# A change to a kernel

A Trainium2 kernel in raw Bass. Each change is traced through the code before it is run; then its result is given, and at the end why.

## The inputs

From the reference program:

~~~python
D_MODEL = 2048
BATCH = 1
SEQ = 256
DEPTH = 2
N_MIXERS = 2
N_A = (DEPTH + N_MIXERS - 1) // N_MIXERS
N_B = DEPTH // N_MIXERS
EPS = 1e-6
ROPE_THETA = 10000.0
A_HEADS = 16
A_HEAD_DIM = D_MODEL // A_HEADS
A_Q_WIDTH = A_HEADS * A_HEAD_DIM
IDX_HEADS = 16
IDX_DIM = 64
TOPK_MAX = 256
Q_BLOCK = 128
A_OFF_K = A_Q_WIDTH
A_OFF_V = A_OFF_K + A_HEAD_DIM
A_OFF_QI = A_OFF_V + A_HEAD_DIM
A_OFF_KI = A_OFF_QI + IDX_HEADS * IDX_DIM
A_OFF_WI = A_OFF_KI + IDX_DIM
A_IN = A_OFF_WI + IDX_HEADS
B_HEADS = 8
B_V_DIM = D_MODEL // B_HEADS
B_QK_DIM = B_V_DIM // 2
CHUNK = 64
B_OFF_K = B_HEADS * B_QK_DIM
B_OFF_V = 2 * B_HEADS * B_QK_DIM
B_OFF_O = B_OFF_V + B_HEADS * B_V_DIM
B_OFF_G = B_OFF_O + B_HEADS * B_V_DIM
B_IN = B_OFF_G + 2 * B_HEADS
M_INIT = -1e30
D_FF = 5632
CONV_WIDTH = 3
kernel_name = "hybrid_dsa_mlstm_convffn"
_drawn_inputs = setup_inputs
def setup_inputs(seed: int = 0) -> dict:
    key = jax.random.key(seed)
    ks = jax.random.split(key, 20)
    def nrm(k, shape, scale):
        return jax.random.normal(k, shape, jnp.float32) * scale
    x = nrm(ks[0], (BATCH, SEQ, D_MODEL), 1.0)
    a_norm = 1.0 + nrm(ks[1], (N_A, D_MODEL), 0.02)
    a_w_in = nrm(ks[2], (N_A, D_MODEL, A_IN), D_MODEL ** -0.5)
    a_q_gain = 1.0 + nrm(ks[3], (N_A, A_HEAD_DIM), 0.02)
    a_k_gain = 1.0 + nrm(ks[4], (N_A, A_HEAD_DIM), 0.02)
    a_idx_k_gain = 1.0 + nrm(ks[5], (N_A, IDX_DIM), 0.02)
    a_w_out = nrm(ks[6], (N_A, A_Q_WIDTH, D_MODEL), A_Q_WIDTH ** -0.5)
    b_norm = 1.0 + nrm(ks[7], (N_B, D_MODEL), 0.02)
    b_w_in = nrm(ks[8], (N_B, D_MODEL, B_IN), D_MODEL ** -0.5)
    b_gate_bias = jnp.concatenate([nrm(ks[9], (N_B, B_HEADS), 0.1),
                                   3.0 + nrm(ks[10], (N_B, B_HEADS), 0.1)], axis=-1)
    b_head_norm = 1.0 + nrm(ks[11], (N_B, B_HEADS * B_V_DIM), 0.02)
    b_w_out = nrm(ks[12], (N_B, B_HEADS * B_V_DIM, D_MODEL), (B_HEADS * B_V_DIM) ** -0.5)
    f_norm = 1.0 + nrm(ks[13], (DEPTH, D_MODEL), 0.02)
    f_w_up = nrm(ks[14], (DEPTH, D_MODEL, 2 * D_FF), D_MODEL ** -0.5)
    f_conv_w = nrm(ks[15], (DEPTH, CONV_WIDTH, D_FF), CONV_WIDTH ** -0.5)
    f_conv_b = nrm(ks[16], (DEPTH, D_FF), 0.02)
    f_w_down = nrm(ks[17], (DEPTH, D_FF, D_MODEL), D_FF ** -0.5)
    return {"x": x, "a_norm": a_norm, "a_w_in": a_w_in, "a_q_gain": a_q_gain,
            "a_k_gain": a_k_gain, "a_idx_k_gain": a_idx_k_gain, "a_w_out": a_w_out,
            "b_norm": b_norm, "b_w_in": b_w_in, "b_gate_bias": b_gate_bias,
            "b_head_norm": b_head_norm, "b_w_out": b_w_out,
            "f_norm": f_norm, "f_w_up": f_w_up, "f_conv_w": f_conv_w,
            "f_conv_b": f_conv_b, "f_w_down": f_w_down}
def setup_inputs(seed=0):
    import zlib
    import numpy as np
    out = dict(_drawn_inputs(seed))
    spreads = {}
    factors = {'a_q_gain': 8.0, 'a_k_gain': 8.0, 'b_norm': 2.98, 'b_head_norm': 6.492, 'f_conv_b': 3.277}
    for name, (base, spread) in spreads.items():
        noise = np.random.default_rng([zlib.crc32(name.encode()), seed]).standard_normal(out[name].shape)
        drawn = base * np.exp(spread * noise) if base else spread * noise
        out[name] = __import__('jax').numpy.asarray(drawn.astype(out[name].dtype))
    for name, factor in factors.items():
        out[name] = (out[name] * factor).astype(out[name].dtype)
    return out
~~~

## The kernel

This version passes the check below. Parts that the changes do not touch are left out, as marked.

~~~python
from contextlib import ExitStack
import concourse.bass as bass
from concourse import mybir
ALU = mybir.AluOpType
ACT = mybir.ActivationFunctionType
F32 = mybir.dt.float32
F32R = mybir.dt.float32r
AX_X = mybir.AxisListType.X
P = 128
D = 2048
T = 256
KT = D // P
NT = D // P
EPS = 1e-6
FF = 5632
HALF = FF // P // 2
QRT = HALF // 2
A_HEADS = 16
IDX_HEADS = 16
IDX_SCALE = IDX_HEADS ** -0.5 * 64 ** -0.5
N_KEEP = 64
B_HEADS = 8
LAYERS = 2
A_N = 4 + IDX_HEADS // 2 + A_HEADS
N_QI = IDX_HEADS // 2
U_KI, U_WI, U_QI = 0, 1, 2
U_K, U_V, U_Q = U_QI + N_QI, U_QI + N_QI + 1, U_QI + N_QI + 2
KEYS = (U_KI, U_K)
UP_N = 2 * HALF
DN_N = 2 * NT
B_N = 1 + 6 * B_HEADS
FFN_N = 2 * (UP_N + DN_N)
U_A = 0
U_OA = U_A + A_N
U_F0 = U_OA + NT
U_B = U_F0 + FFN_N
U_OB = U_B + B_N
U_F1 = U_OB + NT
U_F = [U_F0, U_F1]
X_A = 0
X_OA = X_A + KT
X_F0 = X_OA + A_HEADS
X_B = X_F0 + NT + 2 * HALF
X_OB = X_B + NT
X_F1 = X_OB + NT
X_F = [X_F0, X_F1]
C_F0 = A_N
C_B = C_F0 + 2 * UP_N
C_F1 = C_B + B_N
C_F = [C_F0, C_F1]
PIECES = [(0, 4, 1), (4, 8, 1), (8, 12, 1), (12, 16, 1)]
PIECES_DN = [(0, 4, 1), (4, 8, 1), (8, QRT, 2)]
DEFERRED = {(u + n, p): u * 4 + at for u in (U_OA, U_OB)
            for at, (n, p) in enumerate(((0, 0), (0, 1), (0, 2), (1, 0), (1, 1), (1, 2), (0, 3), (1, 3)), 1)}
def multiplied(U, p=3):
    return DEFERRED.get((U, p), U * 4 + p + 1) if isinstance(U, int) else U * 4 + (p + 1)
MASKED = -3.0e38
PICKED = -3.39e38
PICKED_TEST = -3.38e38
NEG = -1e30
ROT, LOG, TRN, VAL = 4, 5, 6, 7
class Index:
    def __init__(self, turn, mult, add):
        self.turn, self.mult, self.add = turn, mult, add
    def __add__(self, n):
        return Index(self.turn, self.mult, self.add + n)
    def __sub__(self, n):
        return Index(self.turn, self.mult, self.add - n)
    def __mul__(self, n):
        return Index(self.turn, self.mult * n, self.add * n)
    def __floordiv__(self, n):
        assert self.mult % n == 0
        return Index(self.turn, self.mult // n, self.add // n)
    __radd__, __rmul__ = __add__, __mul__
    def value(self):
        scaled = self.turn * self.mult if self.mult > 1 else self.turn
        return scaled + self.add if self.add else scaled
def num(n):
    return n if isinstance(n, int) else n.value()
def exists(n, count):
    return not isinstance(n, int) or 0 <= n < count
def early(n, first):
    return isinstance(n, int) and n < first
def tile(t, n):
    return t[:, n, :] if isinstance(n, int) else t[:, bass.ds(num(n), 1), :].rearrange("p n t -> p (n t)")
def part(t, n, w):
    if isinstance(n, int):
        return t[:, n, w, :]
    return t[:, bass.ds(num(n), 1), w, :].rearrange("p n t -> p (n t)")
def scalar(t, n, *more):
    if isinstance(n, int):
        n = slice(n, n + 1)
    else:
        n = bass.ds(num(n), 1)
    if more:
        return t[:, n, more[0]:more[0] + 1].rearrange("p n m -> p (n m)")
    return t[:, n]
class Count:
    def __init__(self, eng, sem):
        self.eng, self.sem, self.done, self.shift = eng, sem, 0, 0
    def step(self, ins):
        self.done += 1
        ins.then_inc(self.sem, 1)
    def wait(self, but=0):
        self.eng.wait_ge(self.sem, num(self.shift + (self.done - but)))
    def enter(self, turn, per):
        self.first, self.per, self.shift = self.done, per, Index(turn, per, 0)
    def leave(self, turns):
        assert self.done - self.first == self.per, f"{self.done - self.first} steps in the loop, not {self.per}"
        self.done, self.shift = self.first + turns * self.per, 0
def loop(eng, start, stop, size, step, count=None, per=0):
    turns = (stop - start) // size
    assert turns * size == stop - start
    with eng.Fori(0, turns) as turn:
        if count:
            count.enter(turn, per)
        for j in range(size):
            step(Index(turn, size, start + j), start + j)
    if count:
        count.leave(turns)
def build(nc, xT, a_units, a_out, b_units, b_out, f_up, f_down, consts, tables, cols, norms, conv,
          gate_bias, out):
    with ExitStack() as ctx:
        def sb(name, shape, dt=F32):
            return ctx.enter_context(nc.sbuf_tensor(name, shape, dt))
        def sem(name):
            return ctx.enter_context(nc.semaphore(name))
        hT = sb("hT", [P, NT, T])
        xs = sb("xs", [P, KT, 2, T], F32R)
        mid = sb("mid", [P, HALF, 2, T], F32R)
# ... lines 131 to 143 left out
        ysq = sb("ysq", [P, 2, T])
        qT = sb("qT", [P, 2, T])
# ... lines 146 to 149 left out
        sm = sb("sm", [P, 2, 8, 2])
        scr = sb("scr", [P, 24 * T])
        ident, ones = (con[:, n * P:(n + 1) * P] for n in range(2))
        def scratch(first, size):
            return scr[:, first * T:first * T + size]
        trig = scratch(0, 4 * T).rearrange("p (n t) -> p n t", n=4)
        tab = scratch(4, 6 * T).rearrange("p (n t) -> p n t", n=6)
        CQ, SQ, CK, SK, CKI, SKI = (tab[:, n, :] for n in range(6))
        kT = scratch(10, T)
# ... lines 159 to 162 left out
        mbias = scr[:, 15 * T + 3 * P:18 * T]
        lg = scratch(18, 3 * P)
        pT = scr[:, 18 * T + 3 * P:21 * T]
        pp = scratch(21, 6 * P).rearrange("p (n t) -> p n t", n=2)
        QBLK = ((0, P), (P, 3 * P))
        wiN = sb("wiN", [P, 2, IDX_HEADS])
        mx8 = sb("mx8", [P, 2, 8])
# ... lines 170 to 180 left out
        mstore = nc.dram_tensor("mstore", (B_HEADS, 2 * T), F32, kind="Internal").ap()
        bank = ctx.enter_context(nc.psum_tensor("bank", [P, 8, 2 * T], F32))
# ... lines 183 to 193 left out
        s_xhi = sem("x_hi_ready")
# ... lines 195 to 208 left out
        s_y = sem("projection_ready")
        s_vy = sem("v_wi_ready")
        s_sq = sem("projection_squared")
        s_turn = sem("projection_turned")
        s_ss = sem("projection_square_sum")
        s_kx = sem("key_mean_ready")
        s_kr = sem("key_guess_ready")
        s_kT = sem("key_ready")
        s_nat = sem("natural_ready")
        s_natc = sem("natural_copied")
        s_qi = sem("index_query_ready")
        s_isc = sem("index_products")
        s_rl = sem("index_relu")
# ... lines 222 to 225 left out
        s_ms = sem("query_mean_ready")
        s_qT = sem("query_ready")
        s_r0 = sem("query_guess_ready")
        s_log = sem("logits_ready")
        s_nb = sem("softmax_bias_ready")
        s_ex = sem("exp_ready")
        s_pn = sem("probs_ready")
        s_pt = sem("probs_transposed")
        s_ptc = sem("probs_copied")
        s_o = sem("attention_out")
# ... lines 236 to 263 left out
        def _(sp):
            def load(src, U, k, width=KT * P):
                if not early(U, 4):
                    sp.wait_ge(s_lo, num((U - 3) * 4))
                sp.dma_start(raw[:, k % 4, 0:width], src).then_inc(s_raw[k % 4], 16)
# ... lines 269 to 281 left out
            def stream(src, U0, n, width=KT * P, first=0):
                odd = (n - first) % 4
                for j in range(first, first + odd):
                    load(src[j], U0 + j, U0 + j, width)
                first += odd
                loop(sp, first, n, 4, lambda i, k: load(
                    src[bass.ds(num(i), 1)].rearrange("a p n -> (a p) n"), U0 + i, U0 + k, width))
            stream(a_units, U_A, A_N, first=4)
            stream(a_out, U_OA, NT)
            for layer in range(LAYERS):
                for half in range(2):
                    U = U_F[layer] + half * (UP_N + DN_N)
# ... lines 294 to 304 left out
        def _(pool):
            c = Count(pool, s_pool)
            def clear():
                c.step(nc.gpsimd.memset(acc[:], 0.0))
                c.wait()
            def add_square(n):
                c.step(nc.gpsimd.tensor_tensor(sqp[:], tile(hT, n), tile(hT, n), ALU.mult))
                c.wait()
                c.step(nc.gpsimd.tensor_tensor(acc[:], acc[:], sqp[:], ALU.add))
                c.wait()
            def sum_squares(norm):
                pool.wait_ge(s_nsum, num(norm))
                clear()
                def one(n, k):
                    pool.wait_ge(s_h, num((norm - 1) * NT + 1 + n))
                    add_square(n)
                loop(pool, 0, NT, 4, one, c, 8)
                c.step(nc.gpsimd.tensor_copy(sqp[:, 0:1], acc[:, 0:1]))
                c.wait()
                nc.gpsimd.tensor_copy(sqp[:, 1:2], acc[:, 1:2]).then_inc(s_acc, 1)
# ... lines 325 to 359 left out
            def turn_query(h, k):
                free = (s_kT, 2) if early(h, 1) else (s_qi, N_QI) if early(h, 2) else (s_qT, num(h - 1))
                turn(h + (N_QI + 2), k, P, SQ, free)
# ... lines 363 to 383 left out
            def add_head_squares(g):
                pool.wait_ge(s_bsq, g + 1)
                if g:
                    pool.wait_ge(s_bss, g)
                nc.gpsimd.tensor_tensor(sqp[:], ysq[:, 0, :], ysq[:, 1, :], ALU.add).then_inc(s_bsa, 1)
            for h in range(B_HEADS):
                if h:
# ... lines 391 to 401 left out
        def _(act):
            c = Count(act, s_act)
            def split(U, k, pieces=PIECES):
# ... lines 405 to 408 left out
                for p, (a, z, inc) in enumerate(pieces):
# ... lines 410 to 414 left out
                    nc.scalar.activation(whi[:, k % 2, a * P:z * P], raw[:, k % 4, a * P:z * P],
                                         ACT.Copy).then_inc(s_hi, inc)
            def copy_cross(U, k, i, C):
                act.wait_ge(s_mm, num(multiplied(U)))
                if not early(i, 2):
                    act.wait_ge(s_evac, num(U - 1))
                nc.scalar.activation(cross[:, C % 2, :], bank[:, k % 4, T:2 * T],
                                     ACT.Copy).then_inc(s_cross, 1)
            def x_hi(n, norm, sem, value):
                act.wait_ge(sem, num(value))
                nc.scalar.activation(part(xs, n, 0), tile(hT, n), ACT.Copy,
                                     scale=scalar(nrm[:, norm, :], n)).then_inc(s_xhi, 1)
            def guess(dst, tmp, src, done):
                c.step(nc.scalar.activation(tmp, src, ACT.Ln))
                c.wait()
                nc.scalar.activation(dst, tmp, ACT.Exp, scale=-0.5).then_inc(done, 1)
            def norm_guess(norm):
                act.wait_ge(s_nx, num(norm + 1))
                guess(kb[:, 0, :], hn[:, 1, :], hn[:, 0, :], s_nr)
            def a_step(i, k):
                if i == 3:
                    norm_guess(0)
                if exists(i - 2, A_N):
                    copy_cross(i - 2 + U_A, k - 2 + U_A, i - 2, k - 2)
                for n, U in enumerate(KEYS):
                    late = 1 - n
                    if i == U + 2 + late:
                        act.wait_ge(s_y, num((1, N_QI + 2)[n]))
                        nc.scalar.activation(ysq[:, n, :], y[:, 0, :], ACT.Square).then_inc(s_sq, 1)
                    if i == U + 4 + late:
                        act.wait_ge(s_kx, num(n + 1))
                        guess(kb[:, n, :], ysq[:, n, :], hn[:, n, :], s_kr)
                if i == U_WI + 3:
                    act.wait_ge(s_nat, 1)
                    nc.scalar.activation(
                        wiN[:], bank[:, VAL, T:T + 2 * IDX_HEADS].rearrange("p (s d) -> p s d", s=2),
                        ACT.Copy).then_inc(s_natc, 1)
                if i == U_V + 3:
                    act.wait_ge(s_nat, 2)
                    nc.scalar.activation(vN[:], bank[:, VAL, 0:T].rearrange("p (s d) -> p s d", s=2),
                                         ACT.Copy).then_inc(s_natc, 1)
                if isinstance(i, int) and 0 <= i - U_QI - 4 < N_QI:
                    t = i - U_QI - 4
                    for m in range(2):
                        act.wait_ge(s_isc, num(2 * t + m + 1))
                        if t and m == 0:
                            act.wait_ge(s_icomb, num(t))
                        nc.scalar.activation(big[:, m, :], bank[:, LOG + m, 0:3 * P],
                                             ACT.Relu).then_inc(s_rl, 1)
                h, j = i - 14, k - 14
                if exists(h, A_HEADS):
                    act.wait_ge(s_y, num(h + 11))
                    nc.scalar.activation(ysq[:, j % 2, :], y[:, j % 2, :], ACT.Square).then_inc(s_sq, 1)
                if exists(h - 1, A_HEADS):
                    act.wait_ge(s_ms, num(h))
                    m = sm[:, (j - 1) % 2]
                    guess(m[:, 2, :], m[:, 1, :], m[:, 0, :], s_r0)
                if exists(h - 5, A_HEADS):
                    act.wait_ge(s_o, num(h - 4))
                    nc.scalar.activation(part(mid, h - 5, 0), bank[:, VAL, 0:T], ACT.Copy).then_inc(s_xhi, 1)
                if exists(h - 4, A_HEADS):
                    act.wait_ge(s_pt, num(h - 3))
                    nc.scalar.activation(pT[:], bank[:, TRN, 0:3 * P], ACT.Copy).then_inc(s_ptc, 1)
                if exists(h - 2, A_HEADS):
                    act.wait_ge(s_nb, num(h - 1))
                    if not early(h - 2, 2):
                        act.wait_ge(s_pt, num(h - 3))
                    m = sm[:, j % 2]
                    for q, (a, z) in enumerate(QBLK):
                        nc.scalar.activation(pp[:, j % 2, a:z], lg[:, a:z], ACT.Exp, bias=m[:, 4, q:q + 1],
                                             scale=m[:, 3, q:q + 1],
                                             accum_out=m[:, 5, q:q + 1]).then_inc(s_ex, 1)
            def out_step(i, k, layer):
                if exists(i - 3, NT):
                    x_hi(i - 3, 2 * layer + 1, s_h, 2 * layer * NT + (i - 2))
            def up_step(i, k, layer, half):
                U0, C0 = U_F[layer] + half * (UP_N + DN_N), C_F[layer] + half * UP_N
                tiles = (2 * layer + half) * HALF
                if exists(i - 2, UP_N):
                    copy_cross(U0 + i - 2, U0 + k - 2, i - 2, C0 + k - 2)
                if k % 2 == 1:
                    f = (i - 3) // 2
# ... lines 497 to 501 left out
                else:
                    f = (i - 4) // 2
                    if exists(f, HALF):
                        act.wait_ge(s_fh, num(tiles + 1 + f))
                        nc.scalar.activation(part(mid, f, 0), fv[:, 1, :], ACT.Copy).then_inc(s_xhi, 1)
            def down_step(i, k, layer, half):
                if half and k % 2 == 0 and layer < LAYERS - 1:
                    n = (i - 4) // 2
                    if exists(n, NT):
                        x_hi(n, 2 * layer + 2, s_h, (2 * layer + 1) * NT + 1 + n)
            def b_step(i, k):
                if exists(i - 2, B_N):
                    copy_cross(U_B + i - 2, U_B + k - 2, i - 2, C_B + k - 2)
                if i == 2:
                    act.wait_ge(s_gd, 1)
                    c.step(nc.scalar.activation(ysq[0:B_HEADS, 1, :], ysq[0:B_HEADS, 0, :], ACT.Exp, scale=-1.0))
                    c.wait()
                    nc.scalar.activation(big[0:B_HEADS, 0, 0:T], ysq[0:B_HEADS, 1, :], ACT.Ln,
                                         bias=1.0).then_inc(s_ga, 1)
# ... lines 521 to 532 left out
                if i == 4:
                    act.wait_ge(s_gt, 1)
                    nc.scalar.activation(aN[:], bank[:, TRN, 0:2 * B_HEADS].rearrange("p (s h) -> p s h", s=2),
                                         ACT.Copy).then_inc(s_ga, 1)
                r = (k - 1) % 6
                h, j = (i - 1) // 6, (k - 1) // 6
# ... lines 539 to 541 left out
                if r == 1 and exists(g, B_HEADS):
                    exp_o(g, 0)
                    act.wait_ge(s_bh, num(g + 1))
                    nc.scalar.activation(ysq[:], hn[:], ACT.Square).then_inc(s_bsq, 1)
                if r == 2 and exists(g, B_HEADS):
                    exp_o(g, 1)
                    act.wait_ge(s_bx, num(g + 1))
                    guess(big[:, l % 2, 0:T], vT_tmp, bt[:, 0, :], s_br)
                if r == 4 and exists(g, B_HEADS):
                    for m in range(2):
                        act.wait_ge(s_by, num(g * 2 + (m + 1)))
                        nc.scalar.activation(part(mid, g * 2 + m, 0), y[:, m, :], ACT.Copy).then_inc(s_xhi, 1)
                if r == 4 and exists(h, B_HEADS):
                    if early(h, 2):
# ... lines 556 to 565 left out
            def natural(h, m):
                act.wait_ge(s_bvt, num(h * 2 + (m + 1)))
                nc.scalar.activation(vN2[:, :, m * P:(m + 1) * P],
                                     bank[:, (TRN, VAL)[m], 0:T].rearrange("p (s v) -> p s v", s=2),
                                     ACT.Copy).then_inc(s_bvn, 1)
            def exp_o(h, m):
                act.wait_ge(s_bo, num(h * 2 + (m + 1)))
                nc.scalar.activation(so[:, m, :], so[:, m, :], ACT.Exp, scale=-1.0).then_inc(s_boe, 1)
# ... lines 574 to 578 left out
            def a_turn(i, k):
                split(U_A + i, U_A + k)
                a_step(i, k)
            loop(act, 20, A_N, 4, a_turn, c, 4)
            def run_out(layer, U0, N_before, tail):
                def turn(i, k):
                    split(U0 + i, U0 + k)
                    out_step(i, k, layer)
                for i in range(4):
                    split(U0 + i, U0 + i)
                    tail(i)
                    out_step(i, i, layer)
                loop(act, 4, NT, 4, turn)
            def a_tail(i):
                for s in ((A_N,), range(A_N + 1, A_N + 7))[i] if i < 2 else ():
                    a_step(s, s)
            def b_tail(i):
                for s in ((B_N,), range(B_N + 1, B_N + 5))[i] if i < 2 else ():
                    b_step(s, s)
# ... lines 598 to 600 left out
                    def up(i, k):
                        split(U0 + i, U0 + k)
                        up_step(i, k, layer, half)
# ... lines 604 to 613 left out
                    def down(i, k):
                        split(U1 + i, U1 + k, PIECES_DN)
                        down_step(i, k, layer, half)
# ... lines 617 to 632 left out
            def b_turn(i, k):
                split(U_B + i, U_B + k)
                b_step(i, k)
# ... lines 636 to 639 left out
        def _(dve):
            c = Count(dve, s_dve)
            V = nc.vector
            def split(U, k, pieces=PIECES):
                for p, (a, z, inc) in enumerate(pieces):
                    if early(U, 1):
                        for n in range(a, z):
                            x_lo(n, 0, X_A)
                    dve.wait_ge(s_hi, num(U * 4 + (p + 1)))
                    V.tensor_tensor(wlo[:, k % 2, a * P:z * P], raw[:, k % 4, a * P:z * P],
                                    whi[:, k % 2, a * P:z * P].bitcast(F32), ALU.subtract).then_inc(s_lo, inc)
            def step(ins):
                c.step(ins)
                c.wait()
            def evac(U, k, C, k2, dst, done=None, factor=1.0):
                dve.wait_ge(s_cross, num(C + 1))
                V.tensor_tensor(dst, bank[:, k % 4, 0:T], cross[:, k2 % 2, :], ALU.add).then_inc(s_evac, 1)
                dve.wait_ge(s_evac, num(U + 1))
                ins = V.scalar_tensor_tensor(dst, dst, factor, rB[:], ALU.mult, ALU.mult)
                if done is None:
                    step(ins)
                else:
                    ins.then_inc(done, 1)
            def x_lo(n, norm, X):
                dve.wait_ge(s_xhi, num(X + 1 + n))
                V.scalar_tensor_tensor(part(xs, n, 1), tile(hT, n), scalar(nrm[:, norm, :], n),
                                       part(xs, n, 0).bitcast(F32), ALU.mult, ALU.subtract).then_inc(s_x, 1)
            def exact(x, r, tmp, dst, done=None, factor=1.0):
                step(V.tensor_tensor(tmp, r, r, ALU.mult))
                step(V.tensor_tensor(tmp, tmp, x, ALU.mult))
                step(V.tensor_scalar(tmp, tmp, -0.5 * factor, 1.5 * factor, ALU.mult, ALU.add))
                ins = V.tensor_tensor(dst, r, tmp, ALU.mult)
                if done is None:
                    step(ins)
                else:
                    ins.then_inc(done, 1)
            def mean(dst, src, n, done, extra=EPS):
                V.tensor_scalar(dst, src, 1.0 / n, extra, ALU.mult, ALU.add).then_inc(done, 1)
            def norm_factor(norm):
                dve.wait_ge(s_nsum, num(norm + 1))
                mean(hn[:, 0, :], bank[:, VAL, 0:T], D, s_nx)
                dve.wait_ge(s_nr, num(norm + 1))
                exact(hn[:, 0, :], kb[:, 0, :], kb[:, 1, :], rB[:])
            def rotate(n, k, cos, dst, done):
                step(V.tensor_tensor(rp[:, 0, :], y[:, k % 2, :], cos, ALU.mult))
                dve.wait_ge(s_turn, num(n + 1))
                ins = V.tensor_tensor(dst, rp[:, 0, :], turned[k % 2], ALU.add)
                if done is None:
                    step(ins)
                else:
                    ins.then_inc(done, 1)
            def pick_keys(share):
                if share == 0:
                    dve.wait_ge(s_caus, 2)
                for n in range((3, 3, 2)[share]):
                    for q, (a, z) in enumerate(QBLK):
                        if n or share:
                            c.wait(1)
                        c.step(V.max(mx8[:, q, :], score[:, a:z]))
                    for q, (a, z) in enumerate(QBLK):
                        c.wait(1)
                        c.step(V.match_replace(score[:, a:z], mx8[:, q, :], score[:, a:z], PICKED))
                if share < 2:
                    return
                c.wait()
                V.tensor_scalar(mbias[:], score[:], PICKED_TEST, NEG, ALU.is_gt, ALU.mult).then_inc(s_pick, 1)
                dve.wait_ge(s_mask, 2)
            def a_step(i, k):
                if i == 3:
                    norm_factor(0)
                for n, U in enumerate(KEYS):
                    late = 1 - n
                    if i == U + 2 + late:
                        evac(U, U, U, U, y[:, 0, :], s_y)
                    dst = (kiT, kT)[n]
                    if i == U + 3 + late:
                        dve.wait_ge(s_ss, num(n + 1))
                        mean(hn[:, n, :], bank[:, ROT, T:2 * T], P, s_kx)
                        rotate((0, N_QI + 1)[n], 0, (CKI, CK)[n], dst, None)
                    if i == U + 4 + late:
                        dve.wait_ge(s_kr, num(n + 1))
                        exact(hn[:, n, :], kb[:, n, :], hn[:, 1 - n, :], kb[:, n, :])
                        V.tensor_tensor(dst, dst, kb[:, n, :], ALU.mult).then_inc(s_kT, 1)
                if i == U_WI + 2:
                    evac(U_WI, U_WI, U_WI, U_WI, vT[:, 1, :], s_vy, factor=IDX_SCALE)
# ... lines 725 to 735 left out
                if isinstance(i, int) and 0 <= t < N_QI:
# ... lines 737 to 739 left out
                    for m in range(2):
                        dve.wait_ge(s_rl, num(2 * t + m + 1))
                        for q, (a, z) in enumerate(QBLK):
                            ins = V.scalar_tensor_tensor(score[:, a:z], big[:, m, a:z],
                                                         wiN[:, q, 2 * t + m:2 * t + m + 1], score[:, a:z],
                                                         ALU.mult, ALU.add)
                            if m == 0 or q == 0:
                                step(ins)
                    ins.then_inc(s_icomb, 1)
                    dve.wait_ge(s_icomb, num(t + 1))
                h, j = i - 14, k - 14
                if exists(h, A_HEADS):
                    evac(i - 2, k - 2, i - 2, k - 2, y[:, j % 2, :], s_y)
                if exists(h - 1, A_HEADS):
                    m = sm[:, (j - 1) % 2]
                    dve.wait_ge(s_ss, num(h + 2))
                    mean(m[:, 0, :], bank[:, ROT, T:T + 2], P, s_ms)
                    rotate(h + (N_QI + 1), j - 1, CQ, qT[:, (j - 1) % 2, :], s_qT)
                if isinstance(i, int) and 0 <= h < 3:
                    pick_keys(h)
                if exists(h - 2, A_HEADS):
                    m = sm[:, j % 2]
                    dve.wait_ge(s_r0, num(h - 1))
                    exact(m[:, 0, :], m[:, 2, :], m[:, 1, :], m[:, 3, :], factor=P ** -0.5)
                    dve.wait_ge(s_log, num(h - 1))
                    if not early(h - 2, 1):
                        dve.wait_ge(s_ex, num((h - 2) * 2))
                    V.memset(mx8[:, 0, 0:1], 0.0)
                    for q, (a, z) in enumerate(QBLK):
                        c.step(V.tensor_tensor_reduce(lg[:, a:z], bank[:, LOG, a:z], mbias[:, a:z], 1.0, MASKED,
                                                      ALU.add, ALU.max, m[:, 6, q:q + 1]))
                    c.wait()
                    V.scalar_tensor_tensor(m[:, 4, :], m[:, 6, :], -1.0, m[:, 3, :], ALU.mult,
                                           ALU.mult).then_inc(s_nb, 1)
                if exists(h - 3, A_HEADS):
                    m = sm[:, (j - 1) % 2]
                    dve.wait_ge(s_ex, num((h - 2) * 2))
                    step(V.reciprocal(m[:, 7, :], m[:, 5, :]))
                    for q, (a, z) in enumerate(QBLK):
                        ins = V.tensor_scalar(pp[:, (j - 1) % 2, a:z], pp[:, (j - 1) % 2, a:z],
                                              m[:, 7, q:q + 1], None, ALU.mult)
                        if q == 0:
                            c.step(ins)
                    ins.then_inc(s_pn, 1)
                if exists(h - 5, A_HEADS):
                    dve.wait_ge(s_xhi, num(X_OA + (h - 4)))
                    V.tensor_tensor(part(mid, h - 5, 1), bank[:, VAL, 0:T], part(mid, h - 5, 0).bitcast(F32),
                                    ALU.subtract).then_inc(s_x, 1)
            def add_h(n, U_last, k, units, done):
                dve.wait_ge(s_mm, num(multiplied(U_last)))
                step(V.tensor_tensor(tile(hT, n), tile(hT, n), bank[:, k % 4, 0:T], ALU.add))
                V.tensor_tensor(tile(hT, n), tile(hT, n), bank[:, k % 4, T:2 * T],
                                ALU.add).then_inc(s_evac, units)
                dve.wait_ge(s_evac, num(U_last + 1))
                if done:
                    dve.sem_inc(s_h, 1)
            def out_step(i, k, layer):
                U0 = (U_OA, U_OB)[layer]
                if exists(i - 2, NT):
                    add_h(i - 2, U0 + i - 2, U0 + k - 2, 1, True)
                if exists(i - 3, NT):
                    x_lo(i - 3, 2 * layer + 1, X_F[layer])
            def up_step(i, k, layer, half):
# ... lines 803 to 805 left out
                if k % 2 == 0:
                    f = (i - 4) // 2
                    if exists(f, HALF):
                        dve.wait_ge(s_xhi, num(X0 + 1 + f))
                        V.tensor_tensor(part(mid, f, 1), fv[:, 1, :], part(mid, f, 0).bitcast(F32),
                                        ALU.subtract).then_inc(s_x, 1)
                    f = (i - 2) // 2
                    if exists(f, HALF):
# ... lines 814 to 817 left out
                        V.scalar_tensor_tensor(fc[:], fg[:, 2:T + 2], taps[2], fc[:], ALU.mult,
                                               ALU.add).then_inc(s_fc, 1)
                else:
                    f = (i - 3) // 2
# ... lines 822 to 825 left out
            def down_step(i, k, layer, half):
                U0 = U_F[layer] + half * (UP_N + DN_N) + UP_N
                final = half == 1
                if k % 2 == 1:
                    n = (i - 3) // 2
                    if exists(n, NT):
                        add_h(n, U0 + i - 2, U0 + k - 3, 2, final)
                elif final and layer < LAYERS - 1:
                    n = (i - 4) // 2
                    if exists(n, NT):
                        x_lo(n, 2 * layer + 2, X_B)
            def gates():
                G = B_HEADS
# ... lines 839 to 842 left out
                step(V.tensor_scalar(xf, y[32:32 + G, 0, :], gbias[32:32 + G, :], None, ALU.add))
                V.scalar_tensor_tensor(ax, xf, -1.0, xf, ALU.mult, ALU.max).then_inc(s_gd, 1)
                step(V.memset(vT[0:G, 1, :], 1.0))
                dve.wait_ge(s_ga, 1)
# ... lines 847 to 851 left out
                step(V.tensor_tensor_scan(M, a, a, MASKED, ALU.max, ALU.max))
                V.tensor_tensor(hn[0:G, 1, :], B, M, ALU.add).then_inc(s_gd, 1)
            def b_evac(i, k, dst, done, factor=1.0):
                evac(U_B + i - 2, U_B + k - 2, C_B + i - 2, C_B + k - 2, dst, done, factor)
            def b_step(i, k):
# ... lines 857 to 916 left out
            def a_turn(i, k):
                split(U_A + i, U_A + k)
                a_step(i, k)
            loop(dve, 20, A_N, 4, a_turn, c, A_DVE)
            def run_out(layer, U0, tail):
                def turn(i, k):
                    split(U0 + i, U0 + k)
                    out_step(i, k, layer)
                for i in range(4):
                    split(U0 + i, U0 + i)
                    tail(i)
                    out_step(i, i, layer)
                loop(dve, 4, NT, 4, turn, c, 4)
            def a_tail(i):
                for s in ((A_N,), range(A_N + 1, A_N + 7))[i] if i < 2 else ():
                    a_step(s, s)
            def b_tail(i):
                for s in ((B_N,), range(B_N + 1, B_N + 5))[i] if i < 2 else ():
                    b_step(s, s)
# ... lines 936 to 938 left out
                    def up(i, k):
                        split(U0 + i, U0 + k)
                        up_step(i, k, layer, half)
# ... lines 942 to 956 left out
                    def down(i, k):
                        split(U1 + i, U1 + k, PIECES_DN)
                        down_step(i, k, layer, half)
# ... lines 960 to 974 left out
            def b_turn(i, k):
                split(U_B + i, U_B + k)
                b_step(i, k)
# ... lines 978 to 983 left out
        def _(pe):
            mm = nc.tensor.matmul
            def unit(U, k, x, X, first=0, bank_of=None, begin=True, end=True, pieces=PIECES,
                     aside={}, only=range(4)):
                b = (k if bank_of is None else bank_of) % 4
# ... lines 989 to 1004 left out
            def norm_sum(norm):
                if norm == 0:
                    pe.wait_ge(s_con, 16)
                pe.wait_ge(s_acc, num(norm + 1))
                mm(bank[:, VAL, 0:T], ones, acc[:], start=True, stop=True).then_inc(s_nsum, 1)
            def a_stage(i, k):
                if i == 1:
                    norm_sum(0)
                for n, U in enumerate(KEYS):
                    if i == U + 2 - n:
                        pe.wait_ge(s_sq, num(n + 1))
                        if n:
                            pe.wait_ge(s_kx, 1)
                        mm(bank[:, ROT, T:2 * T], ones, ysq[:, n, :], start=True, stop=True).then_inc(s_ss, 1)
                for n, U in enumerate((U_WI, U_V)):
                    if i == U + 1:
# ... lines 1021 to 1027 left out
                if isinstance(i, int) and 0 <= i - U_QI - 2 < N_QI:
                    t = i - U_QI - 2
                    pe.wait_ge(s_qi, num(t + 1))
                    if t == 0:
                        pe.wait_ge(s_kT, 1)
                    else:
                        pe.wait_ge(s_rl, num(2 * t))
                    for m in range(2):
                        rows = slice(64 * m, 64 * m + 64)
                        for q, (a, z) in enumerate(QBLK):
                            ins = mm(bank[:, LOG + m, a:z], qT[rows, t % 2, q * P:(q + 1) * P], kiT[rows, 0:z - a],
                                     start=True, stop=True)
                        ins.then_inc(s_isc, 1)
                h, j = i - 13, k - 13
                if exists(h, A_HEADS):
                    pe.wait_ge(s_sq, num(h + 3))
                    if early(h, 1):
                        pe.wait_ge(s_kx, 2)
                    else:
                        pe.wait_ge(s_ms, num(h))
                    for q in range(2):
                        ins = mm(bank[:, ROT, T + q:T + q + 1], ysq[:, j % 2, q * P:(q + 1) * P], ones[:, 0:1],
                                 start=True, stop=True)
                    ins.then_inc(s_ss, 1)
                if exists(h - 1, A_HEADS):
                    pe.wait_ge(s_qT, num(h))
                    if early(h - 1, 1):
                        pe.wait_ge(s_rl, 16)
                        pe.wait_ge(s_kT, 2)
                    else:
                        pe.wait_ge(s_nb, num(h - 1))
                    for q, (a, z) in enumerate(QBLK):
                        ins = mm(bank[:, LOG, a:z], qT[:, (j - 1) % 2, q * P:(q + 1) * P], kT[:, 0:z - a],
                                 start=True, stop=True)
                    ins.then_inc(s_log, 1)
                if exists(h - 3, A_HEADS):
                    pe.wait_ge(s_pn, num(h - 2))
                    if not early(h - 3, 1):
                        pe.wait_ge(s_ptc, num(h - 3))
                    for s, src in enumerate((0, P, 2 * P)):
                        ins = nc.tensor.transpose(bank[:, TRN, s * P:(s + 1) * P],
                                                  pp[:, (j - 1) % 2, src:src + P], ident)
                    ins.then_inc(s_pt, 1)
                if exists(h - 4, A_HEADS):
                    pe.wait_ge(s_ptc, num(h - 3))
                    if early(h - 4, 1):
                        pe.wait_ge(s_natc, 2)
                    else:
                        pe.wait_ge(s_x, num(X_OA + (h - 4)))
                    mm(bank[:, VAL, 0:T], vN[:, 0, :], pT[:, 0:T], start=True, stop=False)
                    mm(bank[:, VAL, P:T], vN[:, 1, :], pT[:, T:3 * P], start=False, stop=True).then_inc(s_o, 1)
            def b_stage(i, k):
                if i == 0:
                    norm_sum(2)
                if i == 2:
                    pe.wait_ge(s_gd, 2)
                    for s in range(2):
                        ins = nc.tensor.transpose(bank[:, TRN, s * B_HEADS:(s + 1) * B_HEADS],
                                                  kb[0:B_HEADS, 1, s * P:(s + 1) * P], ident[0:B_HEADS, 0:B_HEADS])
                    ins.then_inc(s_gt, 1)
                r = (k - 1) % 6
                h, j = (i - 1) // 6, (k - 1) // 6
                g = h - 1
                if r == 2 and exists(h, B_HEADS):
                    pe.wait_ge(s_bk, num(h + 1))
                    if not early(h, 1):
                        pe.wait_ge(s_bP, num(h))
                    mm(bank[:, LOG, 0:T], kb[:, 1, 0:P], qT[:, j % 2, :], start=True, stop=True)
                    mm(bank[:, LOG, T:3 * P], kb[:, 1, P:T], qT[:, j % 2, P:T], start=True, stop=True).then_inc(s_bS, 1)
                if r in (3, 4) and exists(h, B_HEADS):
                    m = r - 3
                    pe.wait_ge(s_bv, num(h * 2 + (m + 1)))
                    if early(h, 1):
                        pe.wait_ge(*((s_ga, 3), (s_nx, 3))[m])
                    elif m == 0:
                        pe.wait_ge(s_bvn, num(h * 2 - 1))
                    else:
                        pe.wait_ge(s_bh, num(h))
                    for s in range(2):
                        ins = nc.tensor.transpose(bank[:, (TRN, VAL)[m], s * P:(s + 1) * P],
                                                  vT[:, m, s * P:(s + 1) * P], ident)
                    ins.then_inc(s_bvt, 1)
                if r == 5 and exists(h, B_HEADS):
                    pe.wait_ge(s_bvn, num(h * 2 + 2))
                    pe.wait_ge(s_bP, num(h + 1))
                    if not early(h, 1):
                        pe.wait_ge(s_bx, num(h))
                    wt = big[:, j % 2, :]
                    for m in range(2):
                        v = slice(m * P, (m + 1) * P)
                        mm(bank[:, VAL, m * T:(m + 1) * T], vN2[:, 0, v], wt[:, 0:T], start=True, stop=False)
                        mm(bank[:, VAL, m * T + P:(m + 1) * T], vN2[:, 1, v], wt[:, T:3 * P], start=False, stop=True)
                    mm(bank[:, ROT, 0:T], ones, wt[:, 0:T], start=True, stop=False)
                    mm(bank[:, ROT, P:T], ones, wt[:, T:3 * P], start=False, stop=True).then_inc(s_bnum, 1)
                if r == 0 and exists(g, B_HEADS):
                    pe.wait_ge(s_bsa, num(g + 1))
                    mm(bank[:, ROT, T:2 * T], ones, sqp[:], start=True, stop=True).then_inc(s_bss, 1)
            unit(0, 0, xs, X_A)
            for i in range(1, 20):
                unit(i, i, xs, X_A, aside={0: lambda: a_stage(i - 1, i - 1)})
            def a_turn(i, k):
                unit(U_A + i, U_A + k, xs, X_A, aside={0: lambda: a_stage(i - 1, k - 1)})
            loop(pe, 20, A_N, 4, a_turn)
            def run_out(U0, X0, stage, first, last):
                aside = [lambda i=i: stage(i, i) for i in range(first, last)]
                for n in range(2):
                    unit(U0 + n, U0 + n, mid, X0, only=(0, 1, 2),
                         aside={p: aside[3 * n + p] for p in range(3) if 3 * n + p < len(aside)})
                for n in range(2):
                    unit(U0 + n, U0 + n, mid, X0, only=(3,))
                for n in range(2, 4):
                    unit(U0 + n, U0 + n, mid, X0)
                loop(pe, 4, NT, 4, lambda i, k: unit(U0 + i, U0 + k, mid, X0))
# ... lines 1141 to 1150 left out
                    def down(i, k):
                        if k % 2 == 0:
                            unit(U1 + i, U1 + k, mid, X1, 0, U1 + k, True, False, PIECES_DN)
                        else:
                            unit(U1 + i, U1 + k, mid, X1, QRT, U1 + k - 1, False, True, PIECES_DN)
# ... lines 1156 to 1161 left out
            def b_turn(i, k):
                unit(U_B + i, U_B + k, xs, X_B, aside={0: lambda: b_stage(i - 1, k - 1)})
# ... lines 1164 to 1166 left out
A_DVE = 36
UP_DVE = 8
B_DVE = 28
def kernel(**inputs):
# ... lines 1171 to 1173 left out
    def blocks(w, columns, kt=KT):
        w = w[:, columns]
        return w.reshape(kt, P, -1, P).transpose(2, 1, 0, 3).reshape(-1, P, kt * P)
# ... lines 1177 to 1179 left out
    a_cols = np.concatenate([span(ki, wi), span(ki, wi), np.tile(span(wi, wi + IDX_HEADS), 8),
                             span(qi, ki), span(k, qi), span(q, k)])
    i0 = 6144
    gate_rows = np.concatenate([np.tile(span(i0, i0 + 8), 4), np.tile(span(i0 + 8, i0 + 16), 4)])
# ... lines 1184 to 1188 left out
    def up_units(w):
        order = np.concatenate([c + span(f * P, (f + 1) * P) for f in range(2 * HALF) for c in (0, FF)])
        return blocks(w, order).reshape(2, UP_N, P, KT * P)
    def down_units(w):
        w = w.reshape(2, 2, QRT, P, NT, P).transpose(0, 4, 1, 3, 2, 5)
        return w.reshape(2, DN_N, P, QRT * P)
    def column(g):
        return g.reshape(-1, P).T
    eye = np.eye(P, dtype=np.float32)
    ones = np.ones((P, P), np.float32)
    tables = []
    for dim in (P, 64):
# ... lines 1201 to 1203 left out
        tables += [np.tile(np.concatenate([cos, cos]), (P // dim, 1)),
                   np.tile(np.concatenate([sin, -sin]), (P // dim, 1))]
    x = arrays["x"]
    ins = {
# ... lines 1208 to 1216 left out
        "cols": np.stack([arrays["a_q_gain"][0], arrays["a_k_gain"][0], np.tile(arrays["a_idx_k_gain"][0], 2)],
# ... lines 1218 to 1226 left out
    for name, a in ins.items():
        ins[name] = a = np.ascontiguousarray(a)
        args.append(nc.dram_tensor(name, a.shape, mybir.dt.from_np(a.dtype), kind="ExternalInput").ap())
    args.append(nc.dram_tensor("outT", (D, T), F32, kind="ExternalOutput").ap())
# ... lines 1231 to 1234 left out
~~~

## The check

Each version is built for the chip and then run in the instruction-level simulator with its race detector on. The run must end, and the outputs must be finite and agree with the reference within bounds. A version can fail by a data race, a semaphore race, a deadlock, NaN or inf, wrong values, a read of memory that it has not written, or a refusal by the build. The simulator fills memory that was never written with NaN and refuses most reads of bytes that still belong to an earlier tile.

## Change 1, to the kernel above

~~~diff
--- before.py
+++ after.py
@@ -462,16 +462,6 @@
                         nc.scalar.activation(big[:, m, :], bank[:, LOG + m, 0:3 * P],
                                              ACT.Relu).then_inc(s_rl, 1)
                 h, j = i - 14, k - 14
-                if exists(h, A_HEADS):
-                    act.wait_ge(s_y, num(h + 11))
-                    nc.scalar.activation(ysq[:, j % 2, :], y[:, j % 2, :], ACT.Square).then_inc(s_sq, 1)
-                if exists(h - 1, A_HEADS):
-                    act.wait_ge(s_ms, num(h))
-                    m = sm[:, (j - 1) % 2]
-                    guess(m[:, 2, :], m[:, 1, :], m[:, 0, :], s_r0)
-                if exists(h - 5, A_HEADS):
-                    act.wait_ge(s_o, num(h - 4))
-                    nc.scalar.activation(part(mid, h - 5, 0), bank[:, VAL, 0:T], ACT.Copy).then_inc(s_xhi, 1)
                 if exists(h - 4, A_HEADS):
                     act.wait_ge(s_pt, num(h - 3))
                     nc.scalar.activation(pT[:], bank[:, TRN, 0:3 * P], ACT.Copy).then_inc(s_ptc, 1)
@@ -484,6 +474,16 @@
                         nc.scalar.activation(pp[:, j % 2, a:z], lg[:, a:z], ACT.Exp, bias=m[:, 4, q:q + 1],
                                              scale=m[:, 3, q:q + 1],
                                              accum_out=m[:, 5, q:q + 1]).then_inc(s_ex, 1)
+                if exists(h, A_HEADS):
+                    act.wait_ge(s_y, num(h + 11))
+                    nc.scalar.activation(ysq[:, j % 2, :], y[:, j % 2, :], ACT.Square).then_inc(s_sq, 1)
+                if exists(h - 1, A_HEADS):
+                    act.wait_ge(s_ms, num(h))
+                    m = sm[:, (j - 1) % 2]
+                    guess(m[:, 2, :], m[:, 1, :], m[:, 0, :], s_r0)
+                if exists(h - 5, A_HEADS):
+                    act.wait_ge(s_o, num(h - 4))
+                    nc.scalar.activation(part(mid, h - 5, 0), bank[:, VAL, 0:T], ACT.Copy).then_inc(s_xhi, 1)
             def out_step(i, k, layer):
                 if exists(i - 3, NT):
                     x_hi(i - 3, 2 * layer + 1, s_h, 2 * layer * NT + (i - 2))
@@ -704,6 +704,32 @@
                 c.wait()
                 V.tensor_scalar(mbias[:], score[:], PICKED_TEST, NEG, ALU.is_gt, ALU.mult).then_inc(s_pick, 1)
                 dve.wait_ge(s_mask, 2)
+            def probabilities(h, j):
+                if exists(h - 3, A_HEADS):
+                    m = sm[:, (j - 1) % 2]
+                    dve.wait_ge(s_ex, num((h - 2) * 2))
+                    step(V.reciprocal(m[:, 7, :], m[:, 5, :]))
+                    for q, (a, z) in enumerate(QBLK):
+                        ins = V.tensor_scalar(pp[:, (j - 1) % 2, a:z], pp[:, (j - 1) % 2, a:z],
+                                              m[:, 7, q:q + 1], None, ALU.mult)
+                        if q == 0:
+                            c.step(ins)
+                    ins.then_inc(s_pn, 1)
+            def softmax_bias(h, j):
+                if exists(h - 2, A_HEADS):
+                    m = sm[:, j % 2]
+                    dve.wait_ge(s_r0, num(h - 1))
+                    exact(m[:, 0, :], m[:, 2, :], m[:, 1, :], m[:, 3, :], factor=P ** -0.5)
+                    dve.wait_ge(s_log, num(h - 1))
+                    if not early(h - 2, 1):
+                        dve.wait_ge(s_ex, num((h - 2) * 2))
+                    V.memset(mx8[:, 0, 0:1], 0.0)
+                    for q, (a, z) in enumerate(QBLK):
+                        c.step(V.tensor_tensor_reduce(lg[:, a:z], bank[:, LOG, a:z], mbias[:, a:z], 1.0, MASKED,
+                                                      ALU.add, ALU.max, m[:, 6, q:q + 1]))
+                    c.wait()
+                    V.scalar_tensor_tensor(m[:, 4, :], m[:, 6, :], -1.0, m[:, 3, :], ALU.mult,
+                                           ALU.mult).then_inc(s_nb, 1)
             def a_step(i, k):
                 if i == 3:
                     norm_factor(0)
@@ -748,6 +774,10 @@
                     ins.then_inc(s_icomb, 1)
                     dve.wait_ge(s_icomb, num(t + 1))
                 h, j = i - 14, k - 14
+                masked = not isinstance(h, int) or h > 2
+                if masked:
+                    probabilities(h, j)
+                    softmax_bias(h, j)
                 if exists(h, A_HEADS):
                     evac(i - 2, k - 2, i - 2, k - 2, y[:, j % 2, :], s_y)
                 if exists(h - 1, A_HEADS):
@@ -757,30 +787,8 @@
                     rotate(h + (N_QI + 1), j - 1, CQ, qT[:, (j - 1) % 2, :], s_qT)
                 if isinstance(i, int) and 0 <= h < 3:
                     pick_keys(h)
-                if exists(h - 2, A_HEADS):
-                    m = sm[:, j % 2]
-                    dve.wait_ge(s_r0, num(h - 1))
-                    exact(m[:, 0, :], m[:, 2, :], m[:, 1, :], m[:, 3, :], factor=P ** -0.5)
-                    dve.wait_ge(s_log, num(h - 1))
-                    if not early(h - 2, 1):
-                        dve.wait_ge(s_ex, num((h - 2) * 2))
-                    V.memset(mx8[:, 0, 0:1], 0.0)
-                    for q, (a, z) in enumerate(QBLK):
-                        c.step(V.tensor_tensor_reduce(lg[:, a:z], bank[:, LOG, a:z], mbias[:, a:z], 1.0, MASKED,
-                                                      ALU.add, ALU.max, m[:, 6, q:q + 1]))
-                    c.wait()
-                    V.scalar_tensor_tensor(m[:, 4, :], m[:, 6, :], -1.0, m[:, 3, :], ALU.mult,
-                                           ALU.mult).then_inc(s_nb, 1)
-                if exists(h - 3, A_HEADS):
-                    m = sm[:, (j - 1) % 2]
-                    dve.wait_ge(s_ex, num((h - 2) * 2))
-                    step(V.reciprocal(m[:, 7, :], m[:, 5, :]))
-                    for q, (a, z) in enumerate(QBLK):
-                        ins = V.tensor_scalar(pp[:, (j - 1) % 2, a:z], pp[:, (j - 1) % 2, a:z],
-                                              m[:, 7, q:q + 1], None, ALU.mult)
-                        if q == 0:
-                            c.step(ins)
-                    ins.then_inc(s_pn, 1)
+                if not masked:
+                    softmax_bias(h, j)
                 if exists(h - 5, A_HEADS):
                     dve.wait_ge(s_xhi, num(X_OA + (h - 4)))
                     V.tensor_tensor(part(mid, h - 5, 1), bank[:, VAL, 0:T], part(mid, h - 5, 0).bitcast(F32),
@@ -1039,27 +1047,6 @@
                                      start=True, stop=True)
                         ins.then_inc(s_isc, 1)
                 h, j = i - 13, k - 13
-                if exists(h, A_HEADS):
-                    pe.wait_ge(s_sq, num(h + 3))
-                    if early(h, 1):
-                        pe.wait_ge(s_kx, 2)
-                    else:
-                        pe.wait_ge(s_ms, num(h))
-                    for q in range(2):
-                        ins = mm(bank[:, ROT, T + q:T + q + 1], ysq[:, j % 2, q * P:(q + 1) * P], ones[:, 0:1],
-                                 start=True, stop=True)
-                    ins.then_inc(s_ss, 1)
-                if exists(h - 1, A_HEADS):
-                    pe.wait_ge(s_qT, num(h))
-                    if early(h - 1, 1):
-                        pe.wait_ge(s_rl, 16)
-                        pe.wait_ge(s_kT, 2)
-                    else:
-                        pe.wait_ge(s_nb, num(h - 1))
-                    for q, (a, z) in enumerate(QBLK):
-                        ins = mm(bank[:, LOG, a:z], qT[:, (j - 1) % 2, q * P:(q + 1) * P], kT[:, 0:z - a],
-                                 start=True, stop=True)
-                    ins.then_inc(s_log, 1)
                 if exists(h - 3, A_HEADS):
                     pe.wait_ge(s_pn, num(h - 2))
                     if not early(h - 3, 1):
@@ -1076,6 +1063,27 @@
                         pe.wait_ge(s_x, num(X_OA + (h - 4)))
                     mm(bank[:, VAL, 0:T], vN[:, 0, :], pT[:, 0:T], start=True, stop=False)
                     mm(bank[:, VAL, P:T], vN[:, 1, :], pT[:, T:3 * P], start=False, stop=True).then_inc(s_o, 1)
+                if exists(h - 1, A_HEADS):
+                    pe.wait_ge(s_qT, num(h))
+                    if early(h - 1, 1):
+                        pe.wait_ge(s_rl, 16)
+                        pe.wait_ge(s_kT, 2)
+                    else:
+                        pe.wait_ge(s_nb, num(h - 1))
+                    for q, (a, z) in enumerate(QBLK):
+                        ins = mm(bank[:, LOG, a:z], qT[:, (j - 1) % 2, q * P:(q + 1) * P], kT[:, 0:z - a],
+                                 start=True, stop=True)
+                    ins.then_inc(s_log, 1)
+                if exists(h, A_HEADS):
+                    pe.wait_ge(s_sq, num(h + 3))
+                    if early(h, 1):
+                        pe.wait_ge(s_kx, 2)
+                    else:
+                        pe.wait_ge(s_ms, num(h))
+                    for q in range(2):
+                        ins = mm(bank[:, ROT, T + q:T + q + 1], ysq[:, j % 2, q * P:(q + 1) * P], ones[:, 0:1],
+                                 start=True, stop=True)
+                    ins.then_inc(s_ss, 1)
             def b_stage(i, k):
                 if i == 0:
                     norm_sum(2)
~~~

### Trace

1. Hunks in order.
 - ACT `a_step`, removal: the Square, `guess` and `mid` copy blocks leave their place ahead of the `pT` copy. They touch `y`, `ysq`, `sm`, bank VAL, `s_y`, `s_ms`, `s_o`.
 - ACT, insertion: the same blocks after the Exp block.
 - DVE: `probabilities` (`sm`, `pp`, `s_ex`, `s_pn`) and `softmax_bias` (`sm`, `lg`, bank LOG, `s_r0`, `s_log`, `s_nb`) become functions.
 - DVE `a_step`: for h > 2 both run before `evac`; otherwise `softmax_bias` runs after `pick_keys`.
 - PE `a_stage`, removal and insertion: order becomes transposes, attention output, logits, square sum.

2. Can the steps deadlock? ACT step h=2 now waits `s_nb` >= 1 before its Square. DVE step 2 reaches head 0's bias after `evac` (cross copy, already issued at the top of ACT step 2), `s_ss` >= 4 (PE stage 1) and picking; `s_r0` >= 1 is from ACT step 1, `s_log` >= 1 from PE stage 1. At h=6, DVE needs `s_ex` >= 8 (ACT step 5), `s_r0` >= 5 (ACT step 5) and `s_log` >= 5 (PE stage 5); PE stage 6 then needs `s_pn` >= 4, `s_nb` >= 5, `s_qT` >= 6 and `s_sq` >= 9, all from step 6. Each arrow points to the same step or an earlier one, with no return. In the drain, h=19 keeps only output head 15 on PE, behind `s_ptc` >= 16 from ACT step 19. No cycle appears in the printed lines.

3. Are DVE's moved accesses safe? Step 3 runs `probabilities` for head 0: `s_ex` >= 2 covers both Exps and slot 0's `m[:, 5, :]`. `softmax_bias` for head 1 uses slot 1. At step 4 head 2 rewrites slot 0's field 3; the Exp of head 0 that read it was awaited at step 3. `lg` is rewritten after `s_ex` >= 2(h-2). `qT` slot 0 is rewritten by head 2 at step 3, after `s_log` >= 1 at step 2. Those accesses stay ordered. The step count per turn is only rearranged in the loop, where every iteration is masked.

4. ACT's `ysq` and `sm`: Square of head h rewrites the slot of head h-2. In step h-1, `guess` for head h-2 waited `s_ms` >= h-1, and that mean waited for the square sum. This holds in the new order too.

5. PE's LOG and ROT writes carry their own `s_nb` and `s_ms` waits with them, so the exchange leaves those banks protected. TRN is rewritten only after `s_ptc`.

6. Which waits left the front of the `pT` copy? The removed blocks held `s_y` >= h+11, `s_ms` >= h and `act.wait_ge(s_o, num(h - 4))`. Does anything else protect `pT`? The copy writes one unslotted buffer, `scr[:, 18 * T + 3 * P:21 * T]`, for head h-4. Its last reader is the output matmul of head h-5, `mm(bank[:, VAL, 0:T], vN[:, 0, :], pT[:, 0:T], ...)`.

7. First trip: ACT h=5 (i=19) copies head 1 into `pT` after `s_pt` >= 2. PE stage h'=4 (inside unit 18) issues head 1's transposes, whose last increments `s_pt` to 2, and only then waits `s_ptc` >= 1 and issues head 0's matmuls reading `pT`, with `s_o` going to 1. So `s_pt` = 2 comes before those reads. Formerly ACT waited `s_o` >= 1 for the `mid` copy first; now that wait follows the overwrite.

8. Could an earlier wait cover it? ACT's `copy_cross` at i=19 waits for unit 17's `s_mm`, one unit before unit 18, and for `s_evac` >= 16, from an earlier evacuation. ACT step 4 waited for `s_pt` >= 1, `s_nb` >= 3, `s_y` >= 15 and `s_ms` >= 4; these lead back to PE stages up to 3, as DVE step 4 needs logits of head 2 from stage 3. None reaches stage 4's output matmul. `split`'s wait lines are left out (partly), so they are not guessed at. MATMULs complete in program order by the Trainium skill's TensorE page, but that order makes the transpose's increment earlier than the reads, which is the wrong side.

9. Middle trip h=10: copy of head 6 after `s_pt` >= 7, while output of head 5 (`s_o` = 6) comes later in stage 9. Last trip h=19: copy of head 15 after `s_pt` >= 16, while output of head 14 (`s_o` = 15) follows in stage 18. The gap recurs on every head from 1 onward.

10. Weighing: no deadlock, no illegal operand, and unread bytes are not involved. The fault is a write-after-read on `pT` between ACT and PE that no printed wait orders. Wrong values could follow on some schedule, but the unordered pair exists first. The forecast is a data race, at head 1's copy against head 0's output matmul.

Verdict before the run: it fails with a data race (chance of passing: 6 in 100).

### Result

The version failed with a data race.

~~~text
RaceCondition: Single-core race (core 0)
WRITE(scr) without proper synchronization with prior op READ(scr) which is PE instruction #644, but this WRITE is only synchronized with PE instructions through #643.
Prior Instruction I-9371 :  PE Matmult wait:S[natural_copied]>=2 out=[dt.float32@bank_set+3584:[[4096, 128], [1, 256]]] in=[dt.float32@scr_set+4992:[[6144, 128], [1, 256]], dt.float32@scr_set+3072:[[6144, 128], [1, 128]]] start_tensor_calc=True stop_tensor_calc=False tile_size=(128, 128) tile_position=(0, 0) 
Current Instruction I-1598 : ACT Activation wait:S[probs_transposed]>=2 out=[dt.float32@scr_set+4992:[[6144, 128], [1, 384]]] in=[dt.float32@bank_set+3072:[[4096, 128], [1, 384]], 0, 1, 0] func=ActivationFunctionType.Copy  update:S[probs_copied]++1
~~~

## Trying a fix

Steps 6 and 7 found it: ACT I-1598 writes `pT` at scr+4992 after `s_pt` >= 2, ordered only through PE #643, while I-9371 (#644) reads it. The copy must wait for `s_o` >= h-4 from head 1 onward; the moved blocks can stay.

~~~diff
--- before.py
+++ after.py
@@ -465,4 +465,6 @@
                 if exists(h - 4, A_HEADS):
                     act.wait_ge(s_pt, num(h - 3))
+                    if not early(h - 4, 1):
+                        act.wait_ge(s_o, num(h - 4))
                     nc.scalar.activation(pT[:], bank[:, TRN, 0:3 * P], ACT.Copy).then_inc(s_ptc, 1)
                 if exists(h - 2, A_HEADS):
~~~

The `s_o` increment sits on the second output matmul, so `s_o` >= h-4 covers both reads of `pT` by head h-5. That output is in PE stage h-1, behind `s_ptc` >= h-4 and, after head 0, `s_x`, both supplied by step h-1, so no cycle appears. Head 0 skips the wait, and no counter changes. The remaining risk is a second unordered pair in a left-out line, hidden by the first; the moved `sm`, `pp`, `lg` and `ysq` accesses look ordered. Chance of passing: 90 in 100.

The patched version passed the check.

The run confirms that `s_o` >= h-4 before the copy orders it behind both reads of `pT`; the patched version was not run on a chip. It cures the fault and keeps every reordering of the change. It gives up the copy's overlap with the previous head's output matmuls, which one buffer cannot allow; a second `pT` slot, not tried here, would be another place to mend. The `mid` copy's own `s_o` wait now repeats it, except at h = 20.

## Why change 1 failed

The rule comes from the message and the code: a write over a buffer that another engine reads must be ordered, by its own wait or by an earlier one, after the buffer's last read. Before the change, the `mid` copy's `s_o` wait gave `pT` that protection by its place in the step. The Trainium skill's overview says the engines run in parallel and unsynchronized access to one memory is a real hazard, so a chip could mix head 1's probabilities into head 0's output (not run).

The trace in hindsight. The forecast of a data race was right, and steps 6 and 7 decided it. Step 7 has one slip: "only then waits `s_ptc` >= 1". At h = 4 the transposes already wait `pe.wait_ge(s_ptc, num(h - 3))`, which is 1, so that wait also stands before them; the output block repeats it. The finding is unaffected, since the `pT` reads still follow the `s_pt` increment. Step 6 quotes the first of the two output matmuls as the last reader of `pT`; the last is the second, which reads `pT[:, T:3 * P]` and raises `s_o`. Step 8 left `split`'s partly hidden waits open; the message settles that doubt, since they do not order the copy behind the read. The patched version keeps all the reorderings, so the check raised nothing against those cleared in steps 2 to 5.

To carry over. When blocks are reordered within one engine's step, list for each moved wait the later writes it also protected, above all those to a single-slot buffer, and check that the remaining wait follows the buffer's last read and not merely an earlier instruction of the reading engine.
